# A change to a kernel

A Trainium2 kernel in Tile. Each change is traced through the code before it is run; then its result is given, and at the end why.

## The inputs

From the reference program:

~~~python
D_MODEL = 1024
BATCH = 1
SEQ = 256
DEPTH = 2
N_MIXERS = 2
N_NSA_LAYERS = (DEPTH + 1) // 2
N_DIFF_LAYERS = DEPTH // 2
HEAD_DIM = 64
ROPE_DIM = HEAD_DIM // 4
ROPE_THETA = 500000.0
NSA_HEADS = D_MODEL // HEAD_DIM
NSA_GROUPS = 4
NSA_HPG = NSA_HEADS // NSA_GROUPS
CMP_BLOCK = 32
CMP_STRIDE = 16
CMP_HIDDEN = 2 * HEAD_DIM
SEL_BLOCK = 64
SEL_TOPK = 16
WINDOW = 512
NSA_Q_CHUNK = 64
NSA_Q_W = NSA_HEADS * HEAD_DIM
NSA_KV_W = NSA_GROUPS * HEAD_DIM
NSA_IN = NSA_Q_W + 6 * NSA_KV_W + 3 * NSA_HEADS
DIFF_HEADS = D_MODEL // (2 * HEAD_DIM)
DIFF_V_DIM = 2 * HEAD_DIM
DIFF_W = DIFF_HEADS * 2 * HEAD_DIM
DIFF_IN = 3 * DIFF_W
ATT_BLOCK = 128
D_FF = 4 * D_MODEL
EPS = 1e-6
NEG_INF = -1e30
SEL_FORCE = 1e6
kernel_name = "hybrid_nsa_diffattn_adaln_trunk"
~~~

The reference program's inputs, by name, type and shape:

~~~text
x: float32 [1, 256, 1024]
c: float32 [1, 1024]
positions: int32 [1, 256]
ln_mix_g: float32 [2, 1024]
ln_mlp_g: float32 [2, 1024]
w_ada: float32 [2, 1024, 6144]
b_ada: float32 [2, 6144]
w_mlp_in: float32 [2, 1024, 4096]
w_mlp_out: float32 [2, 4096, 1024]
nsa_w_in: float32 [1, 1024, 2608]
nsa_b_gate: float32 [1, 48]
nsa_q_gain: float32 [1, 64]
nsa_k_gain: float32 [1, 3, 64]
nsa_pe_k: float32 [1, 32, 64]
nsa_w_ck1: float32 [1, 2048, 128]
nsa_w_ck2: float32 [1, 128, 64]
nsa_pe_v: float32 [1, 32, 64]
nsa_w_cv1: float32 [1, 2048, 128]
nsa_w_cv2: float32 [1, 128, 64]
nsa_w_out: float32 [1, 1024, 1024]
diff_w_in: float32 [1, 1024, 3072]
diff_q_gain: float32 [1, 64]
diff_k_gain: float32 [1, 64]
diff_lq1: float32 [1, 64]
diff_lk1: float32 [1, 64]
diff_lq2: float32 [1, 64]
diff_lk2: float32 [1, 64]
diff_subln_g: float32 [1, 128]
diff_w_out: float32 [1, 1024, 1024]
~~~

## The kernel

This version passes the check below. Parts that the changes do not touch are left out, as marked.

~~~python
import math
from contextlib import ExitStack
import concourse.bass as bass
import concourse.tile as tile
from concourse import mybir
from concourse._compat import with_exitstack
F32 = mybir.dt.float32
F32R = mybir.dt.float32r
BF16 = mybir.dt.bfloat16
I32 = mybir.dt.int32
AF = mybir.ActivationFunctionType
ALU = mybir.AluOpType
AX = mybir.AxisListType
PSUM = bass.MemoryType.PSUM
P = 128
D = 1024
KT = D // P
S = 256
DFF = 4096
EPS = 1e-6
# ... lines 21 to 27 left out
def body(ctx: ExitStack, tc: tile.TileContext, a):
    nc = tc.nc
    vec, act, pool, pe = nc.vector, nc.scalar, nc.gpsimd, nc.tensor
    cp = ctx.enter_context(tc.tile_pool(name="cp", bufs=1))
    wp = ctx.enter_context(tc.tile_pool(name="wp", bufs=1))
    tp = ctx.enter_context(tc.tile_pool(name="tp", bufs=1))
    ap_ = ctx.enter_context(tc.tile_pool(name="ap", bufs=1))
# ... lines 35 to 46 stand in the diff
        return w4("z4", F32R).rearrange("p (i s) -> p i s", i=4)
    def small(shape, name, bufs=3, dt=F32):
        return sp.tile(shape, dt, name=name, tag=name, bufs=bufs)
    def split(h, l, src):
        act.copy(h, src)
        vec.tensor_tensor(l, src, h.bitcast(F32), op=ALU.subtract)
    def mm3(out, x, w, start, stop):
        pe.matmul(out, x[0], w[0], start=start, stop=False, skip_group_check=True)
        pe.matmul(out, x[0], w[1], start=False, stop=False, skip_group_check=True)
        pe.matmul(out, x[1], w[0], start=False, stop=stop, skip_group_check=True)
# ... lines 57 to 62 stand in the diff
            f = next(g, None)
            if f is not None:
                yield f
    def chain(*gens):
        for g in gens:
            yield from g
# ... lines 69 to 109 left out
    def run_late(hold):
        while late:
            ada_pe(*late.pop(0), hold, "sc")
    def ada_pe(rs, n, fin, hold, tag="tr"):
        m = n // P
        ps = bank(tag)
        for k in range(KT):
            c = k % 4
            w = rs[k * m // KT].rearrange("p (k n) -> p k n", n=n)[:, k % (KT // m)]
            pe.matmul(ps[32 * c : 32 * c + 32, 0:n], condz[:, k], w, start=k < 4, stop=k >= 4,
                      skip_group_check=True, tile_position=(0, 32 * c))
        acc = tmp()[:, 0:n]
        act.copy(acc, ps[:, 0:n])
        if hold is None:
# ... lines 124 to 129 stand in the diff
            pend.pop(0)()
    def do_unit(u, hold=None):
        kind, i = units[u][0:2]
        if kind == "w":
            flush()
        issue(i + ahead_dma[0])
        r = raws.pop(i)
        if kind == "w":
            n = units[u][2]
            pos["split"] += 1
            hi, lo = halves[0][pos["split"] % len(halves[0])]
            h, l = (w4(x, F32R)[:, 0:n] for x in ("wh", "wl"))
# ... lines 142 to 151 left out
        elif kind == "p":
            n = units[u][3]
            rs = [r] + [raws.pop(i + j) for j in range(1, n // P)]
# ... lines 155 to 158 left out
        else:
            _, _, st, k, fin, with_pool = units[u]
            with tc.high_priority(-50):
# ... lines 162 to 165 left out
                    vec.tensor_scalar(st["acc"], r, c, None, op0=ALU.mult)
                elif with_pool:
                    vec.tensor_scalar(r, r, c, None, op0=ALU.mult)
                    pool.tensor_tensor(st["acc"], st["acc"], r, op=ALU.add)
                else:
                    vec.scalar_tensor_tensor(st["acc"], r, c, st["acc"], op0=ALU.mult, op1=ALU.add)
            if k == KT - 1:
                fin(st["acc"])
    def done_to(u, hold=None):
        while pos["unit"] <= u:
            pos["unit"] += 1
            do_unit(pos["unit"] - 1, hold)
    def use(u, only=False):
        ahead = look[0] if only else 0
        for v in range(u, len(units)):
            if units[v][0] == "w":
# ... lines 182 to 187 stand in the diff
        h, l = done.pop(u)
        return lambda c, w: (h[:, c : c + w], l[:, c : c + w])
    def weave(side, fill):
        for n in side:
            for _ in range(n or 0):
                next(fill, None)
        for _ in fill:
            pass
    first = cp.tile([P, P + 8], F32, name="first")
    ident, invf = first[:, 0:P], first[:, P : P + 8]
    consts = cp.tile([P, 256 + 34 + 8], F32, name="consts")
    stage = [small([P, 512], "qn", 2) for _ in range(2)]
# ... lines 200 to 222 left out
    nhalf = cp.tile([P, 1], F32, name="nhalf")
# ... lines 224 to 231 left out
    def rsqrt_mean(ss, w, shape, name, bufs=3):
        m, r, t = (small(shape, name + c, bufs) for c in "mrt")
        vec.tensor_scalar(m, ss, 1.0 / w, EPS, op0=ALU.mult, op1=ALU.add)
        act.activation(t, m, AF.Ln)
        act.activation(r, t, AF.Exp, scale=-0.5)
        vec.tensor_tensor(t, r, r, op=ALU.mult)
        vec.tensor_tensor(t, t, m, op=ALU.mult)
        vec.tensor_scalar(t, t, -0.5, 1.5, op0=ALU.mult, op1=ALU.add)
        vec.tensor_tensor(r, r, t, op=ALU.mult)
        return r
    warm = bank("sc")
    def keep_warm(n):
        for _ in range(n):
# ... lines 245 to 252 left out
    act.activation(cex, ccol, AF.Exp, scale=-1.0)
    act.preload_act_table_set("trig_and_small")
    vec.tensor_scalar(cex, cex, 1.0, None, op0=ALU.add)
    vec.reciprocal(cex, cex)
    cond = cp.tile([P, 8], F32, name="cond")
    vec.tensor_tensor(cond, ccol, cex, op=ALU.mult)
# ... lines 259 to 269 left out
    gates_row = {}
    def ada_cols_pe(acc, bk=None):
# ... lines 272 to 280 left out
        bk = bank()
# ... lines 282 to 299 left out
    def set_scale(l, m, k0, cs):
        n = cs.shape[1]
        b0 = 48 * l + 24 * m + 8 + k0
        c0 = 96 + 16 * m + 8 * l + k0
# ... lines 304 to 310 left out
    def gate_bias(l, m):
        g = cp.tile([P, D], F32, name="g", tag="g", bufs=1)
        c0 = (2 + 3 * m) * D
# ... lines 314 to 316 left out
        bk = bank()
        pe.matmul(bk, onesP, acc, start=True, stop=True)
        ns = slice(n * 512, (n + 1) * 512)
        vec.tensor_tensor(g[:, ns], bk, g[:, ns], op=ALU.add)
    def fin_gate(l, m):
        def f(acc):
            c0 = (2 + 3 * m) * D
            b = small([P, 256], "gb", 1)
            pool.memset(b, 0.0)
            nc.gpsimd.dma_start(b.rearrange("(c r) n -> c r n", c=4)[:, 0], a["b_ada"][l, c0 : c0 + D].rearrange("(c n) -> c n", c=4))
            bk = bank()
            for c in range(4):
                pe.matmul(bk[32 * c : 32 * c + 32, 0:256], onesP[:, 0:32], acc[:, 256 * c : 256 * c + 256], start=True,
                          stop=True, skip_group_check=True, tile_position=(0, 32 * c))
            row = tmp()[:, 0:256]
            vec.tensor_tensor(row, bk[:, 0:256], b, op=ALU.add)
            d = dp.tile([4, 256], F32, name="grow")
            nc.gpsimd.dma_start(d, row.rearrange("(c r) n -> c r n", c=4)[:, 0])
            g = cp.tile([P, D], F32, name="g", tag="g", bufs=1)
            nc.gpsimd.dma_start(g, d.rearrange("(o c) n -> o (c n)", o=1).to_broadcast([P, D]))
            gates_row[l, m] = g
        return f
    def fin_gate_pe(l, m):
        def f(acc):
            g = gate_bias(l, m)
            for n in range(2):
                gate_half(g, n, acc[:, n * 512 : (n + 1) * 512])
            gates_row[l, m] = g
        return f
    def plan_part_pe(l, m, j, late=False):
        g = {}
        def src(n):
            c0 = (3 * m + j) * D + 512 * n
            return lambda i: [(k2, a["w_ada"][l, 256 * i : 256 * i + 256, c0 : c0 + 512]
                               .rearrange("(k p) n -> p k n", p=P))]
        def fin(n):
            def f(acc, bk=None):
                if j < 2:
                    (set_shift, set_scale)[j](l, m, 4 * n, ada_cols_pe(acc))
                    return
                if n == 0:
                    g[0] = gate_bias(l, m)
                gate_half(g[0], n, acc)
                gates_row[l, m] = g[0]
            return f
        return [lambda n=n: plan_ada_pe(src(n), fin(n), late=late) for n in range(2)]
# ... lines 363 to 365 left out
    w_in = a["nsa_w_in"].rearrange("o (k p) n -> p (o k) n", p=P)
# ... lines 367 to 369 left out
    def plan_rows(src3, c0, parts=((),) * 4):
        us = []
        for i in range(4):
            us.append(plan((k2, src3[:, 2 * i : 2 * i + 2, c0 : c0 + 512])))
            for q in parts[i]:
                q()
        return us
    def plan_nsa_out(f, n, e):
        return plan(*[((lambda r, h=h: k2(r[64 * h : 64 * h + 64])), w_no[f, h, :, 2 * e : 2 * e + 2, n * 512 : (n + 1) * 512])
                      for h in range(2)])
    def plan_diff_out(f, n, e):
        return plan((k2, w_do[:, f, 2 * e : 2 * e + 2, n * 512 : (n + 1) * 512]))
    U = {}
    for k in range(KT):
        plan_first(k)
        U["first", k] = len(units) - 1
# ... lines 386 to 407 stand in the diff
        NB = DFF // 512
        def up(b):
            for f2 in range(2):
                c0 = b * 512 + f2 * 256
                U["up", l, b, f2] = []
                for e in range(2):
                    U["up", l, b, f2].append(plan((k4, w1[:, 4 * e : 4 * e + 4, c0 : c0 + 256])))
                    yield
        def down(b):
            for n in range(2):
                U["dn", l, b, n] = []
# ... lines 419 to 430 left out
        for _ in parts:
            pass
        for _ in down(NB - 1):
# ... lines 434 to 441 left out
    for nm, c0, i in (("q", 0, 0), ("k", 1536, 1), ("q", 512, 1), ("v", 2048, 0), ("v", 2560, 1)):
# ... lines 443 to 478 left out
        bk = bank()
# ... lines 480 to 488 left out
    vec.tensor_scalar(kk, ang, INV2PI, RND, op0=ALU.mult, op1=ALU.add)
    vec.tensor_scalar(kk, kk, RND, None, op0=ALU.subtract)
# ... lines 491 to 494 left out
    vec.tensor_tensor(aab, aab, ang, op=ALU.max)
# ... lines 496 to 515 left out
    for r0, n, src in ((33, 1, a["nsa_q_gain"]), (34, 3, a["nsa_k_gain"].rearrange("o j d -> (o j) d")),
                       (37, 1, a["diff_q_gain"]), (38, 1, a["diff_k_gain"])):
        nc.gpsimd.dma_start(rows[r0 : r0 + n, :].rearrange("p (h d) -> p h d", h=2),
                            src[:, None, :].to_broadcast([n, 2, 64]))
    gbg = cp.tile([P, 128], F32, name="gbg")
    for c0, src in ((0, a["nsa_q_gain"][:, 0:16]), (16, a["nsa_k_gain"][0, 1:2, 0:16]), (32, a["nsa_k_gain"][0, 2:3, 0:16]),
                    (48, a["diff_q_gain"][:, 0:16]), (64, a["diff_k_gain"][:, 0:16]), (80, a["nsa_b_gate"])):
        n = src.shape[1]
# ... lines 524 to 531 stand in the diff
        i = act.activation(hk, hk, AF.Identity, scale=modA[0, 0][:, k : k + 1], bias=modB[0, 0][:, k : k + 1])
        split(hh[:, k], hl[:, k], hk)
        return i
    def kv_products(k):
        wu = [done.pop(u) for u in U["kv", k]]
# ... lines 537 to 540 left out
        for bk, c0 in ((b_kc, 0), (b_vc, 256)):
# ... lines 542 to 544 left out
        for t in range(2):
            ts = slice(t * P, (t + 1) * P)
# ... lines 547 to 554 left out
        for bk, copy in ((b_kc, vec.tensor_copy), (b_vc, act.copy)):
# ... lines 556 to 581 left out
    grot = cp.tile([P, 5], F32, name="grot")
    identb = cp.tile([P, P], BF16, name="identb")
# ... lines 584 to 638 left out
    gq_full, gk0 = cols[:, 33:34], cols[:, 34:35]
    startup.close()
    ctx.enter_context(tc.issue_after(ld_i.ins))
    def rope(q, j, t, nh):
        q2 = q[:, :, 0:16].rearrange("p h (r f) -> p h r f", r=2)
        A = small([P, 8, 2, 8], "ropeA", 1)[:, 0:nh]
        B = small([P, 8, 2, 8], "ropeB", 1)[:, 0:nh]
        for o, cs in ((A, 0), (B, 1)):
            vec.tensor_tensor(o, q2, csg[:, j, cs, t][:, None, :, :].to_broadcast([P, nh, 2, 8]), op=ALU.mult)
        vec.tensor_tensor(q[:, :, 0:8], A[:, :, 0], B[:, :, 1], op=ALU.subtract)
# ... lines 649 to 663 stand in the diff
                for h in range(2):
                    vec.tensor_tensor(qh.rearrange("p (i h) d -> p h i d", h=2)[:, h], src[:, 4 * h : 4 * h + 4],
                                      r[:, 4 * h : 4 * h + 4, None].to_broadcast([P, 4, 64]), op=ALU.mult)
            else:
                vec.tensor_tensor(qh, src, r[:, :, None].to_broadcast([P, nh, 64]), op=ALU.mult)
            qs.append(q)
        yield fill
        if plain is not None:
            for t, q in enumerate(qs):
# ... lines 673 to 676 left out
        for t, q in enumerate(qs):
            rope(q.rearrange("p (h d) -> p h d", d=64), j, t, nh)
        yield fill
        for t, q in enumerate(qs):
            bk = bank()
            for i in range(n // P):
                pe.transpose(bk[:, i * P : (i + 1) * P], q[:, i * P : (i + 1) * P], ident)
            finish(t, bk)
    def to_q4(dst, gain):
        def f(t, bk):
            n = dst.shape[1]
            act.activation(dst[:, :, t * P : (t + 1) * P], bk[:, 0 : n * P].rearrange("p (i s) -> p i s", i=n), AF.Copy,
# ... lines 689 to 695 stand in the diff
            for k in range(KT):
# ... lines 697 to 703 stand in the diff
                for k2 in range(2):
                    k = 2 * e + k2
                    for t in range(2):
                        ts = slice(t * P, (t + 1) * P)
                        mm3(bks[t], (hh[:, k, ts], hl[:, k, ts]), w(k2 * 512, 512), k == 0, k == KT - 1)
# ... lines 709 to 716 stand in the diff
    pool.memset(kcbd, 0.0)
# ... lines 718 to 724 stand in the diff
        for t in range(2):
            gz = small([P, 48], "gz", 2)
            vec.tensor_tensor(gz, b_v[t][:, 256:304], bg, op=ALU.add)
            act.activation(gz, gz, AF.Exp, scale=-1.0)
            vec.tensor_scalar(gz, gz, 1.0, None, op0=ALU.add)
            vec.reciprocal(gates[:, t].rearrange("p h j -> p (h j)"), gz)
            vec.tensor_scalar(gcmp[:, t], gates[:, t, :, 0], rowm[:, t : t + 1], None, op0=ALU.mult)
        yield 0
    def compress():
# ... lines 734 to 750 left out
        vec.tensor_scalar(he, he, 1.0, None, op0=ALU.add)
# ... lines 752 to 754 left out
        tb = bank()
        pe.transpose(tb[:, 0:P], he, ident)
        hid = small([P, 4, 16], "hid", 1)
        vec.tensor_copy(hid.rearrange("p g c -> p (g c)"), tb[:, 0:64])
        hidv = tmp()[:, 0:256].rearrange("p (q i c) -> p q i c", q=2, i=4)
        vec.tensor_copy(hidv, tb[:, 64:P].rearrange("p (q c) -> p q c", q=2)[:, :, None, :].to_broadcast([P, 2, 4, 32]))
        yield 1
        kb = bank()
        for h in range(2):
            pe.matmul(kb[64 * h : 64 * h + 64, 0:32], w2c[0], hid.rearrange("p (gp h) c -> p h gp c", h=2)[:, h],
                      start=True, stop=True, skip_group_check=True)
        sq = small([P, 32], "csq", 1)
        act.activation(sq, kb[:, 0:32], AF.Square)
# ... lines 768 to 774 stand in the diff
        sb = bank()
        pe.matmul(sb[:, 0:32], bdones, sq, start=True, stop=True)
        rr = rsqrt_mean(sb[:, 0:32], 64, [P, 32], "cr", 1)
        for h in range(2):
            ps_ = slice(64 * h, 64 * h + 64)
# ... lines 780 to 782 left out
    zs = []
    def cmp_branch(hf, qC):
        bk = bank()
        for i in range(4):
            pe.matmul(bk[32 * i : 32 * i + 32, 0:256], kcbd[:, hf].rearrange("p h c -> p (h c)"), qC[:, i], start=True,
                      stop=True, skip_group_check=True, tile_position=(0, 32 * i))
        sT = tmp()[:, 0:256]
        act.copy(sT, bk[:, 0:256])
        bk = bank()
        for t in range(2):
            pe.transpose(bk[:, t * P : (t + 1) * P], sT[:, t * P : (t + 1) * P], ident)
        sc = tmp()[:, 0:256].rearrange("p (t e c) -> p t e c", t=2, e=8)
        bv = bk[:, 0:256].rearrange("p (t e c) -> p t e c", t=2, e=8)
        mx = small([P, 2, 8], "cmx", 2)
        for t in range(2):
            vec.tensor_tensor(sc[:, t], bv[:, t], mcmp[:, t][:, None, :].to_broadcast([P, 8, 16]), op=ALU.add)
        vec.reduce_max(mx, sc, axis=AX.X)
        vec.tensor_tensor(sc, sc, mx[:, :, :, None].to_broadcast([P, 2, 8, 16]), op=ALU.subtract)
        act.activation(sc, sc, AF.Exp, scale=0.125)
        sm = small([P, 2, 8], "csm", 2)
        vec.reduce_sum(sm, sc, axis=AX.X)
        vec.reciprocal(sm, sm)
        gv = gcmp[:, :, 8 * hf : 8 * hf + 8].rearrange("p t (h i) -> p t i h", h=2)
        smv = sm.rearrange("p t (i h) -> p t i h", h=2)
        for t in range(2):
            vec.tensor_tensor(smv[:, t], smv[:, t], gv[:, t], op=ALU.mult)
        vec.tensor_tensor(sc, sc, sm[:, :, :, None].to_broadcast([P, 2, 8, 16]), op=ALU.mult)
        yield 1 - hf
        bk = bank()
        for t in range(2):
            pe.transpose(bk[:, t * P : (t + 1) * P], sc[:, t].rearrange("p e c -> p (e c)"), ident)
        pc = small([P, S], "pcT", 2)
        act.copy(pc, bk[:, 0:256])
# ... lines 816 to 941 stand in the diff
        return bks, first(), second()
    def residual(t, c0, cn, bk, g):
        ns = slice(c0, c0 + cn)
        y = tmp()[:, 0:cn]
        vec.tensor_tensor(y, bk, g[:, ns], op=ALU.mult)
        vec.tensor_tensor(xt[:, t, ns], xt[:, t, ns], y, op=ALU.add)
    def prenorm(l, m, t, ss):
        xh = norm_rows(t, ss)
        ts = slice(t * P, (t + 1) * P)
        yield
        for q in range(2):
# ... lines 953 to 956 left out
            for j in range(4):
# ... lines 958 to 962 left out
                act.activation(h4[:, j], bk[:, j * P : (j + 1) * P], AF.Identity, scale=modA[l, m][:, k : k + 1],
                               bias=modB[l, m][:, k : k + 1])
            yield
            qs = slice(4 * q, 4 * q + 4)
            vec.tensor_copy(hh[:, qs, ts], h4)
            vec.tensor_tensor(hl[:, qs, ts], h4, hh[:, qs, ts].bitcast(F32), op=ALU.subtract)
            yield
    def sublayer_end(steps, bks, g, l, m, nxt, hold):
        flush()
        pre = {}
# ... lines 973 to 979 stand in the diff
        for i, (t, n) in enumerate(steps):
            if i < 3:
                done_to(nxt[i])
            else:
                next(pre[0])
            res(t, n)
            if i in (1, 2):
                next(pre[0])
        for _ in pre[0]:
            pass
        done_to(nxt[-1])
# ... lines 991 to 1000 stand in the diff
            s2 = tmp()
            act.activation(s2, r, AF.Square)
            return s2
        def up_first(nb):
            zs = [(z4(), z4()) for _ in range(nb)]
            hid.update(enumerate(zs))
            ws = {}
            def products(b, t):
                ts = slice(t * P, (t + 1) * P)
                if t == 0:
                    ws[b] = [[use(u) for u in U["up", l, b, f2]] for f2 in range(2)]
# ... lines 1012 to 1017 left out
            def back(b, t, s2):
                ts = slice(t * P, (t + 1) * P)
                tb = bank()
# ... lines 1021 to 1023 left out
            prev = None
            for t in range(2):
                for b in range(nb):
# ... lines 1027 to 1029 left out
                    prev = (b, t, s2)
            back(*prev)
        def up(b):
            zh, zl = z4(), z4()
            bks = [bank("sc") for _ in range(2)]
            for f2 in range(2):
                for e, u in enumerate(U["up", l, b, f2]):
                    w = use(u)
                    for k4_ in range(4):
                        k = 4 * e + k4_
                        for f in range(2):
                            mm3(bks[f2][:, f * S : (f + 1) * S], w(k4_ * 256 + f * P, P), (hh[:, k], hl[:, k]),
                                k == 0 and f == 0, k == KT - 1)
                fs = slice(2 * f2, 2 * f2 + 2)
                split(zh[:, fs].rearrange("p f s -> p (f s)"), zl[:, fs].rearrange("p f s -> p (f s)"),
                      relu2(bks[f2]))
            hid[b] = (zh, zl)
# ... lines 1047 to 1053 stand in the diff
            for n in range(2):
                for e, u in enumerate(U["dn", l, b, n]):
                    w = use(u)
                    for t in range(2):
                        down_part(b, zs, t, n, e, w)
        def last():
            zs = hid.pop(NB - 1)
            ws = [[use(u, True) for u in U["dn", l, NB - 1, n]] for n in range(2)]
            for t in range(2):
                for n in range(2):
                    if l == 0 or t * n == 0:
                        for e in range(2):
                            down_part(NB - 1, zs, t, n, e, ws[n][e])
                        yield t, n
# ... lines 1068 to 1080 stand in the diff
        nb = 2
        up_first(nb)
        while held:
            held.pop(0)()
        for b in range(1, NB):
            if b >= nb:
                up(b)
# ... lines 1088 to 1106 stand in the diff
    look[0], ahead_dma[0] = 6, 8
    halves[0] = [(vec.tensor_copy, pool), (act.copy, vec), (act.copy, pool), (act.copy, vec)]
    o4 = [(z4(), z4()) for _ in range(2)]
    lp = small([64, 2], "lp", 1)
    vec.tensor_tensor(lp, cols[0:64, 40:42], cols[0:64, 42:44], op=ALU.mult)
    lps = bank()
    pe.matmul(lps[:, 0:2], onesP[0:64, :], lp, start=True, stop=True)
    le = small([P, 2], "le", 1)
    act.activation(le, lps[:, 0:2], AF.Exp)
    nlam = cp.tile([P, 1], F32, name="nlam")
    vec.tensor_tensor(nlam, le[:, 0:1], le[:, 1:2], op=ALU.subtract)
    vec.tensor_scalar(nlam, nlam, LAM_INIT, -1.0, op0=ALU.add, op1=ALU.mult)
    class Head:
# ... lines 1120 to 1141 stand in the diff
        def trans(s):
            tb = bank()
            for e in range(3):
                pe.transpose(tb[:, e * P : (e + 1) * P], s.pr[:, 0, e * P : (e + 1) * P], ident)
            s.pt = small([P, 384], "pT", 4)
            act.copy(s.pt, tb[:, 0:384])
        def values(s):
            ob = bank()
            hs = slice(s.h * P, (s.h + 1) * P)
            pe.matmul(ob[:, 0:P], s.pt[:, 0:P], vt[0][:, hs], start=True, stop=True)
            pe.matmul(ob[:, P:S], s.pt[:, P : 2 * P], vt[0][:, hs], start=True, stop=False)
            pe.matmul(ob[:, P:S], s.pt[:, 2 * P : 3 * P], vt[1][:, hs], start=False, stop=True)
            sq = tmp()[:, 0:P]
            ss = small([P, 2], "dss")
            for t in range(2):
                act.activation(sq, ob[:, t * P : (t + 1) * P], AF.Square, accum_out=ss[:, t : t + 1])
            m, r = small([P, 2], "dnm2"), small([P, 2], "dnr")
            vec.scalar_tensor_tensor(m, ss, 1.0 / 128, s.cf[:, 1], op0=ALU.mult, op1=ALU.add)
            pool.tensor_tensor(r, m, nhalf.to_broadcast([P, 2]), op=ALU.pow)
            s.on = small([P, 512], "qn", 2)[:, 0:256].rearrange("p (t d) -> p t d", t=2)
            for t in range(2):
                vec.tensor_scalar(s.on[:, t], ob[:, t * P : (t + 1) * P], r[:, t : t + 1], None, op0=ALU.mult)
        def finish(s):
            bk = bank()
            for t in range(2):
                pe.transpose(bk[:, t * P : (t + 1) * P], s.on[:, t], ident)
            oh, ol = (z[:, s.i] for z in o4[s.h // 4])
            act.activation(oh, bk[:, 0:256], AF.Copy, scale=subg)
            vec.scalar_tensor_tensor(ol, bk[:, 0:256], subg, oh.bitcast(F32), op0=ALU.mult, op1=ALU.subtract)
    hs = [Head(h) for h in range(8)]
# ... lines 1172 to 1183 left out
    kTs = [q4(), q4()]
    vt = [w4("vt") for _ in range(2)]
    bk0 = proj_first(U["dk", 0])
    while held:
        held.pop(0)()
    bq0, gq = proj_rows(U["dq", 0])
    weave(head_norms(bk0, 4, 8, to_q4(kTs[0], grot[:, 4:5])), gq)
    bufs = {("q", 0): bq0, ("k", 0): bk0}
    qTs = [q4(), q4()]
    def after(nm, j):
        b = bufs[nm, j]
        if nm == "v":
            return v_evac(j, b)
        i, dst = (4, kTs[j]) if nm == "k" else (3, qTs[j])
# ... lines 1198 to 1204 stand in the diff
    bks, first, second = out_proj(o4, U["do", 0], U["do", 1])
    weave(chain(after(*last), heads("F2 V3 S7 E7 C6 T6 . F3 V4 C7 T7 . F4 V5 . V6 F5 V7 F6 F7")), first)
    sublayer_end(second, bks, (1, 0), 1, 1, U["up", 1, 0, 0] + U["up", 1, 0, 1], held)
    acc, last = mlp(1)
    ov = a["out"].rearrange("o (t p) d -> p (o t) d", p=P)
# ... lines 1210 to 1216 stand in the diff
def shape_constants():
    import numpy as np
    c = np.zeros((P, 384 + 8 + 34 + 8), np.float32)
    c[:, 0:128] = np.eye(P)
    c[:, 128:136] = np.float32(500000.0) ** (-np.arange(0, 16, 2, dtype=np.float32) / np.float32(16))
# ... lines 1222 to 1237 left out
def kernel(**inputs):
# ... lines 1239 to 1243 left out
    def add(name, arr):
# ... lines 1245 to 1255 left out
~~~

## The check

Each version is built for the chip and then run in the instruction-level simulator with its race detector on. The run must end, and the outputs must be finite and agree with the reference within bounds. A version can fail by a data race, a semaphore race, a deadlock, NaN or inf, wrong values, a read of memory that it has not written, or a refusal by the build. The simulator fills memory that was never written with NaN and refuses most reads of bytes that still belong to an earlier tile. Tile gives a tile its slot at its first write; tiles of one tag take their slots in the order in which the code first writes them, while other ready work may be reordered; a deadlock over slots is found when the kernel is built.

## Change 1, to the kernel above

~~~diff
--- before.py
+++ after.py
@@ -35,12 +35,19 @@
     sp = ctx.enter_context(tc.tile_pool(name="sp", bufs=1))
     pp = ctx.enter_context(tc.tile_pool(name="pp", bufs=1, space=PSUM))
     dp = ctx.enter_context(tc.tile_pool(name="dp", bufs=3, space=bass.MemoryType.DRAM))
+    sc_banks = pp.tile([P, 2, 512], F32, name="sc")
+    sc_next = [0]
     def bank(tag="tr"):
-        return pp.tile([P, 512], F32, name=tag, tag=tag, bufs={"acc": 4, "sc": 2, "tr": 2}[tag])
+        if tag == "sc":
+            sc_next[0] += 1
+            return sc_banks[:, sc_next[0] % 2]
+        return pp.tile([P, 512], F32, name=tag, tag=tag, bufs=2)
+    def acc2():
+        return pp.tile([P, 2, 512], F32, name="acc", tag="acc", bufs=2)
     def tmp():
         return tp.tile([P, 512], F32, name="t", tag="t", bufs=6)
     def w4(name, dt=F32):
-        return wp.tile([P, 1024], dt, name=name, tag="w", bufs=32)
+        return wp.tile([P, 1024], dt, name=name, tag="w", bufs=31)
     def q4():
         return w4("q4").rearrange("p (i s) -> p i s", i=4)
     def z4():
@@ -57,6 +64,7 @@
     look, ahead_dma = [3], [16]
     items, units = [], []
     pos = {"dma": 0, "unit": 0, "split": 0}
+    fence = [None]
     halves = [[(act.copy, vec)]]
     def take(g, n):
         for _ in range(n):
@@ -124,6 +132,13 @@
             fin(acc)
         else:
             hold.append(lambda: fin(acc, ps[:, n:]))
+    def ada_steps():
+        hold = []
+        for u in U["ada"]:
+            done_to(u, hold)
+            yield
+            while hold:
+                hold.pop(0)()
     pend = []
     def flush():
         while pend:
@@ -182,6 +197,8 @@
                 ahead += 1
                 if v > u and ahead > look[0] - 1:
                     break
+            if v == fence[0]:
+                break
             done_to(v)
             if only:
                 break
@@ -386,22 +403,19 @@
         U["kv", k] = [plan((lambda r, n=n: r[:, 0:n], w_in[:, k, c0 : c0 + n]), n=n)
                       for c0, n in ((1024, 1024), (2048, 560))]
     U["q", 0] = plan_rows(w_in, 0)
+    U["q", 1] = plan_rows(w_in, 512)
+    U["ada"] = []
     dg = plan_part(0, 0, 2)
-    later = plan_part_pe(0, 1, 0) + plan_part_pe(0, 1, 1)
-    def others(i):
-        if i in (3, 4, 5, 6):
-            later.pop(0)()
-        for _ in take(dg, (0, 1, 1, 1, 2, 2, 2, 2)[i]):
+    for f in plan_part_pe(0, 1, 0) + plan_part_pe(0, 1, 1):
+        for _ in take(dg, 2):
             pass
-    U["q", 1] = plan_rows(w_in, 512, [[lambda i=i: others(i)] for i in range(4)])
-    U["o", 0], U["o", 1] = [], []
-    for n in range(2):
-        for e in range(2):
-            U["o", 0].append(plan_nsa_out(0, n, e))
-            others(4 + 2 * n + e)
-    for n in range(2):
-        for e in range(2):
-            U["o", 1].append(plan_nsa_out(1, n, e))
+        U["ada"].append(len(units) - 1)
+        f()
+        U["ada"].append(len(units) - 1)
+    for _ in dg:
+        pass
+    U["o", 0] = [plan_nsa_out(0, n, e) for n in range(2) for e in range(2)]
+    U["o", 1] = [plan_nsa_out(1, n, e) for n in range(2) for e in range(2)]
     def plan_mlp(l, extra):
         w1 = a["w_mlp_in"][l].rearrange("(k p) n -> p k n", p=P)
         w2 = a["w_mlp_out"][l].rearrange("(f p) n -> p f n", p=P)
@@ -524,8 +538,9 @@
         nc.gpsimd.dma_start(gbg[:, c0 : c0 + n], src.to_broadcast([P, n]))
     for j, n in enumerate(("diff_lq1", "diff_lq2", "diff_lk1", "diff_lk2")):
         nc.gpsimd.dma_start(rows[40 + j : 41 + j, 0:64], a[n])
-    b_kc, b_vc, b_ks = bank("acc"), bank("acc"), bank("acc")
-    b_m = [bank("acc"), bank("sc")]
+    b_c, b_s = acc2(), acc2()
+    b_kc, b_vc, b_ks = b_c[:, 0], b_c[:, 1], b_s[:, 0]
+    b_m = [b_s[:, 1], bank("sc")]
     b_v = [bank("sc"), bank("tr")]
     def modulate(k):
         hk = hf4[k // 4][:, k % 4]
@@ -649,15 +664,17 @@
         vec.tensor_tensor(q[:, :, 8:16], A[:, :, 1], B[:, :, 0], op=ALU.add)
     def head_norms(blocks, j, nh, finish, perm=False, plain=None, fill=1):
         n = nh * 64
-        rs, qs = [], []
-        for b in blocks:
+        qs = []
+        ss, rs = (small([P, 2, nh], f"{c}{nh}", 2) for c in ("hns", "hnr"))
+        for t, b in enumerate(blocks):
             sq = tmp()[:, 0:n]
             act.activation(sq, b, AF.Square)
-            ss = small([P, 8], "hns")[:, 0:nh]
-            vec.reduce_sum(ss, sq.rearrange("p (h d) -> p h d", d=64), axis=AX.X)
-            rs.append(rsqrt_mean(ss, 64, [P, nh], f"hn{nh}"))
+            vec.reduce_sum(ss[:, t], sq.rearrange("p (h d) -> p h d", d=64), axis=AX.X)
+        vec.tensor_scalar(ss, ss, 1.0 / 64, EPS, op0=ALU.mult, op1=ALU.add)
+        pool.tensor_tensor(rs, ss, nhalf[:, :, None].to_broadcast([P, 2, nh]), op=ALU.pow)
         yield fill
-        for b, r in zip(blocks, rs):
+        for t, b in enumerate(blocks):
+            r = rs[:, t]
             q = small([P, 512], "qn", 2)[:, 0:n]
             qh, src = (z.rearrange("p (h d) -> p h d", d=64) for z in (q, b))
             if perm:
@@ -689,7 +706,8 @@
                            scale=gain)
         return f
     def proj_first(us):
-        bks = [bank("acc") for _ in range(2)]
+        b2 = acc2()
+        bks = [b2[:, t] for t in range(2)]
         ws = [use(u) for u in us]
         for t in range(2):
             ts = slice(t * P, (t + 1) * P)
@@ -697,7 +715,8 @@
                 mm3(bks[t], (hh[:, k, ts], hl[:, k, ts]), ws[k // 2](k % 2 * 512, 512), k == 0, k == KT - 1)
         return bks
     def proj_rows(us):
-        bks = [bank("acc") for _ in range(2)]
+        b2 = acc2()
+        bks = [b2[:, t] for t in range(2)]
         def steps():
             for e, u in enumerate(us):
                 w = use(u)
@@ -709,8 +728,10 @@
                 yield
         return bks, steps()
     kT = w4("kT").rearrange("p (b g s) -> p b g s", b=2, g=2)
-    vt = [w4("vt") for _ in range(2)]
-    vcp = [v[:, 512:1024].rearrange("p (g i d) -> p g i d", g=2, i=4) for v in vt]
+    va = cp.tile([P, 2, 8, 65], F32, name="va")
+    pool.memset(va[:, :, :, 64], 1.0)
+    vc = w4("vc").rearrange("p (q e d) -> p q e d", q=2, e=8)
+    vcp = [vc[:, q].rearrange("p (g i) d -> p g i d", g=2) for q in range(2)]
     gates = cp.tile([P, 2, 16, 3], F32, name="gates")
     gcmp = cp.tile([P, 2, 16], F32, name="gcmp")
     kcbd = cp.tile([P, 2, 2, 16], F32, name="kcbd")
@@ -718,7 +739,7 @@
     for br in range(2):
         for t in range(2):
             vps = b_m[t][:, 0:256] if br == 0 else b_v[t][:, 0:256]
-            act.copy(vt[t][:, 256 * br : 256 * br + 256], vps)
+            act.copy(va[:, t, 4 * br : 4 * br + 4, 0:64], vps.rearrange("p (g d) -> p g d", g=4))
     def kv_post():
         yield from head_norms([b_ks[:, 0:256], b_ks[:, 256:512]], 1, 4, to_q4(kT[:, 0], grot[:, 1:2]))
         yield from head_norms([b_m[0][:, 256:512], b_m[1][:, 256:512]], 2, 4, to_q4(kT[:, 1], grot[:, 2:3]))
@@ -768,7 +789,7 @@
         for gp in range(2):
             vb = bank()
             pe.matmul(vb[:, 0:64], hidv[:, gp].rearrange("p i c -> p (i c)"), w2c[1], start=True, stop=True)
-            vec.tensor_tensor(vt[gp][:, 512:1024].rearrange("p (e d) -> p e d", e=8),
+            vec.tensor_tensor(vc[:, gp],
                               vb[:, 0:64][:, None, :].to_broadcast([P, 8, 64]),
                               own[:, :, None].to_broadcast([P, 8, 64]), op=ALU.mult)
         yield 1
@@ -816,126 +837,119 @@
         pcs[hf] = pc
     pcs = {}
     T2 = ((0, slice(0, 128)), (1, slice(128, 384)))
-    def score_banks(q, k, tag):
-        bks = [bank(tag)[:, 0:384] for _ in range(2)]
-        for bk in bks:
-            pe.matmul(bk.rearrange("p (e s) -> p e s", e=3)[:, 0:3:2], identb,
+    def scores(bks, q, k):
+        for h in range(2):
+            pe.matmul(bks[:, h, 0:384].rearrange("p (e s) -> p e s", e=3)[:, 0:3:2], identb,
                       maskb[:, None, :].to_broadcast([P, 2, P]), start=True, stop=False, skip_group_check=True)
         for t, sl in T2:
-            for h, bk in enumerate(bks):
+            for h in range(2):
                 hs = slice(64 * h, 64 * h + 64)
-                pe.matmul(bk[:, sl], q[hs, t * P : (t + 1) * P], k[hs, 0 : (t + 1) * P], start=False, stop=True,
+                pe.matmul(bks[:, h, sl], q[hs, t * P : (t + 1) * P], k[hs, 0 : (t + 1) * P], start=False, stop=True,
                           skip_group_check=True)
-        return bks
     def row_max(bks, nm):
-        for h, bk in enumerate(bks):
-            vec.tensor_reduce(nm[:, h], bk.rearrange("p (e s) -> p e s", e=3), axis=AX.X, op=ALU.max, negate=True)
-        vec.tensor_tensor(nm[:, :, 1], nm[:, :, 1], nm[:, :, 2], op=ALU.min)
-    def exp_rows(bks, pr, nm, sm):
-        for h, bk in enumerate(bks):
+        for t, sl in T2:
+            vec.tensor_reduce(nm[:, t], bks[:, :, sl], axis=AX.X, op=ALU.max, negate=True)
+    def exp_rows(bks, pr, nm, sm=None):
+        for h in range(2):
             for t, sl in T2:
-                act.activation(pr[:, h, sl], bk[:, sl], AF.Exp, bias=nm[:, h, t : t + 1], accum_out=sm[:, h, t : t + 1])
+                kw = {} if sm is None else dict(accum_out=sm[:, t, h : h + 1])
+                act.activation(pr[:, h, sl], bks[:, h, sl], AF.Exp, bias=nm[:, t, h : h + 1], **kw)
     class Pair:
-        def __init__(s, hf, i, qT):
-            s.hf, s.i, s.qT = hf, i, qT
-            s.nm, s.sm = small([P, 2, 2, 3], "nm"), small([P, 2, 2, 2], "sm")
+        def __init__(s, hf, i):
+            s.hf, s.i = hf, i
+            s.nm = small([P, 2, 2, 2], "nm")
             s.pr = ap_.tile([P, 2, 2, 384], F32, name="pr", tag="pr", bufs=2)
             s.pts, s.bks = {}, {}
         def scores(s, br):
-            s.bks[br] = score_banks(s.qT[:, s.i], kT[:, br, s.hf], ("sc", "acc")[br])
+            s.bks[br] = acc2() if br else sc_banks
+            scores(s.bks[br], qTs[s.hf][:, s.i], kT[:, br, s.hf])
             row_max(s.bks[br], s.nm[:, br])
         def exps(s, br):
-            exp_rows(s.bks.pop(br), s.pr[:, br], s.nm[:, br], s.sm[:, br])
-        def norms(s, br):
-            vec.reciprocal(s.sm[:, br], s.sm[:, br])
-        def scale(s, br, h):
-            head = 8 * s.hf + 4 * h + s.i
-            for t, sl in T2:
-                pool.tensor_scalar(s.pr[:, br, h, sl], s.pr[:, br, h, sl], s.sm[:, br, h, t : t + 1],
-                                   gates[:, t, head, 1 + br : 2 + br], op0=ALU.mult, op1=ALU.mult)
-        def trans(s, br, h):
-            tb = bank()
-            for e in range(3):
-                pe.transpose(tb[:, e * P : (e + 1) * P], s.pr[:, br, h, e * P : (e + 1) * P], ident)
-            pt = small([P, 384], "pT", 4)
-            (act.copy, vec.tensor_copy)[h](pt, tb[:, 0:384])
-            s.pts[br, h] = pt
-        def values(s, oh, ol):
-            ob = bank()
-            g0 = 2 * s.hf
+            exp_rows(s.bks.pop(br), s.pr[:, br], s.nm[:, br])
+        def trans(s, br):
+            for h in range(2):
+                tb = bank()
+                for e in range(3):
+                    pe.transpose(tb[:, e * P : (e + 1) * P], s.pr[:, br, h, e * P : (e + 1) * P], ident)
+                pt = small([P, 384], "pT", 4)
+                (act.copy, vec.tensor_copy)[h](pt, tb[:, 0:384])
+                s.pts[br, h] = pt
+        def values(s):
+            ob = acc2()
+            ov = ob[:, :, 0:260].rearrange("p t (e d) -> p t e d", d=65)
             for br in range(2):
                 for h in range(2):
-                    vs = slice(256 * br + 64 * (g0 + h), 256 * br + 64 * (g0 + h) + 64)
-                    pe.matmul(ob[64 * h : 64 * h + 64, 0:256], vt[0][:, vs], s.pts[br, h][:, 0:256], start=br == 0,
-                              stop=False, skip_group_check=True)
-                for h in range(2):
-                    vs = slice(256 * br + 64 * (g0 + h), 256 * br + 64 * (g0 + h) + 64)
-                    pe.matmul(ob[64 * h : 64 * h + 64, P:S], vt[1][:, vs], s.pts[br, h][:, 256:384], start=False,
-                              stop=False, skip_group_check=True)
+                    e = 2 * br + h
+                    g = 4 * br + 2 * s.hf + h
+                    pt = s.pts[br, h]
+                    for t, kt, b in ((0, 0, 0), (1, 0, 1), (1, 1, 2)):
+                        pe.matmul(ov[:, t, e], pt[:, b * P : (b + 1) * P], va[:, kt, g], start=kt == 0 and e == 0,
+                                  stop=kt == t, skip_group_check=True)
+            rs = small([P, 2, 2, 2], "rs")
+            r3 = rs.rearrange("p t b h -> p t (b h)")
+            vec.reciprocal(r3, ov[:, :, :, 64])
+            a0 = 8 * s.hf + s.i
+            vec.tensor_tensor(rs, rs, gates[:, :, a0 : a0 + 5 : 4, 1:3].rearrange("p t h b -> p t b h"), op=ALU.mult)
+            s.on = tmp().rearrange("p (t e d) -> p t e d", t=2, e=4)
+            for t in range(2):
+                vec.tensor_tensor(s.on[:, t], ov[:, t, :, 0:64], r3[:, t, :, None].to_broadcast([P, 4, 64]), op=ALU.mult)
+        def finish(s):
+            bk = bank()
             for h in range(2):
-                pe.matmul(ob[64 * h : 64 * h + 64, 0:256], vcp[s.hf][:, h, s.i], pcs[s.hf], start=False, stop=True,
+                pe.matmul(bk[64 * h : 64 * h + 64, 0:256], vcp[s.hf][:, h, s.i], pcs[s.hf], start=True, stop=False,
                           skip_group_check=True)
-            split(oh[:, s.i], ol[:, s.i], ob[:, 0:256])
-    def pairs(hf, qT, prev=None):
-        for i in range(4):
-            cur = Pair(hf, i, qT)
-            cur.scores(0)
-            yield 0
-            if prev is not None:
-                for h in range(2):
-                    prev.scale(0, h)
-                    prev.trans(0, h)
-            cur.scores(1)
-            cur.exps(0)
-            yield 1 if hf == 0 or i > 0 else 0
-            if prev is not None:
-                for h in range(2):
-                    prev.scale(1, h)
-                    prev.trans(1, h)
-                yield 0
-                prev.values(*o4[prev.hf])
-            cur.exps(1)
-            cur.norms(0)
-            cur.norms(1)
-            prev = cur
-        left.append(prev)
-    def drain(prev):
-        yield 1
-        for br in range(2):
-            for h in range(2):
-                prev.scale(br, h)
-                prev.trans(br, h)
-        yield 1
-        prev.values(*o4[prev.hf])
-    left = []
-    def drain_last():
-        yield from drain(left.pop())
-    def out_proj(o, us0, us1, half=False):
-        bks = [[None, None], [None, None]]
+            for t in range(2):
+                for br in range(2):
+                    pe.matmul(bk[:, t * P : (t + 1) * P], s.on[:, t, 2 * br : 2 * br + 2].rearrange("p e d -> p (e d)"),
+                              ident, start=False, stop=br == 1, skip_group_check=True)
+            split(o4[s.hf][0][:, s.i], o4[s.hf][1][:, s.i], bk[:, 0:256])
+    def pairs():
+        prev = last = None
+        for n in range(9):
+            cur = Pair(n // 4, n % 4) if n < 8 else None
+            if cur:
+                cur.scores(0)
+            if prev:
+                prev.trans(0)
+            yield 1
+            if cur:
+                cur.exps(0)
+                cur.scores(1)
+            if prev:
+                prev.trans(1)
+            yield 1
+            if cur:
+                cur.exps(1)
+            if last:
+                last.finish()
+            if prev:
+                prev.values()
+            yield 1
+            prev, last = cur, prev
+        last.finish()
+    def out_proj(o, us0, us1, by_t=False):
+        bks = [None, None]
         def one(f, n, e, w, t):
-            if bks[t][n] is None:
-                bks[t][n] = bank("acc")
+            if bks[t] is None:
+                bks[t] = acc2()
             for i in (2 * e, 2 * e + 1):
                 ts = slice(t * P, (t + 1) * P)
-                mm3(bks[t][n], (o[f][0][:, i, ts], o[f][1][:, i, ts]), w((i - 2 * e) * 512, 512), f == 0 and i == 0,
+                mm3(bks[t][:, n], (o[f][0][:, i, ts], o[f][1][:, i, ts]), w((i - 2 * e) * 512, 512), f == 0 and i == 0,
                     f == 1 and i == 3)
         def first():
-            for j, u in enumerate(us0):
-                n, e = (j // 2, j % 2) if half else (j % 2, j // 2)
-                if half and n == 1:
-                    break
-                w = use(u)
-                for t in range(2):
-                    one(0, n, e, w, t)
-                yield
+            ws = {}
+            for t0 in range(2 if by_t else 1):
+                for j, u in enumerate(us0):
+                    n, e = (j // 2, j % 2) if by_t else (j % 2, j // 2)
+                    if t0 == 0:
+                        ws[j] = use(u, by_t)
+                    for t in ((t0,) if by_t else range(2)):
+                        one(0, n, e, ws[j], t)
+                    yield
         def second():
-            ws0 = [use(u, True) for u in us0[2:]] if half else []
             ws = [use(u, True) for u in us1]
             for t in range(2):
                 for n in range(2):
-                    if n == 1:
-                        for e, w in enumerate(ws0):
-                            one(0, n, e, w, t)
                     for e in range(2):
                         one(1, n, e, ws[2 * n + e], t)
                     yield t, n
@@ -973,7 +987,7 @@
         def res(t, n):
             if n == 0:
                 pre[t] = small([P, 2, 2], "lnss")
-            residual(t, 512 * n, 512, bks[t][n], gates_row[g])
+            residual(t, 512 * n, 512, bks[t][:, n], gates_row[g])
             sum_sq(t, n, pre[t])
             if n == 1:
                 pre[t] = prenorm(l, m, t, pre[t])
@@ -991,10 +1005,11 @@
         run_late(hold)
         for _ in pre[1]:
             pass
+    tail = []
     def mlp(l):
         NB = DFF // 512
         hid = {}
-        acc = [[bank("acc") for _ in range(2)] for _ in range(2)]
+        acc = [acc2(), acc2()]
         def relu2(bk):
             r = tmp()
             act.activation(r, bk, AF.Relu)
@@ -1047,7 +1062,7 @@
         def down_part(b, zs, t, n, e, w):
             ts = slice(t * P, (t + 1) * P)
             for f in (2 * e, 2 * e + 1):
-                mm3(acc[t][n], (zs[0][:, f, ts], zs[1][:, f, ts]), w((f - 2 * e) * 512, 512), b == 0 and f == 0,
+                mm3(acc[t][:, n], (zs[0][:, f, ts], zs[1][:, f, ts]), w((f - 2 * e) * 512, 512), b == 0 and f == 0,
                     b == NB - 1 and f == 3)
         def down(b):
             zs = hid.pop(b)
@@ -1068,13 +1083,13 @@
                         continue
                     ts = slice(P, S)
                     rest = bank("sc")[:, 0:256]
-                    for c0, out in ((0, acc[1][1][:, 0:256]), (256, rest)):
+                    for c0, out in ((0, acc[1][:, 1, 0:256]), (256, rest)):
                         for f in range(4):
                             mm3(out, (zs[0][:, f, ts], zs[1][:, f, ts]), ws[1][f // 2](f % 2 * 512 + c0, 256),
                                 c0 > 0 and f == 0, f == 3)
                         if c0 == 0:
                             yield t, n
-                    acc[1].append(rest)
+                    tail.append(rest)
                     yield t, 2
         look[0], ahead_dma[0] = 6, 14
         halves[0] = [(act.copy, pool), (act.copy, vec), (act.copy, vec)]
@@ -1088,19 +1103,21 @@
             down(b - 1)
         return acc, last()
     look[0], ahead_dma[0] = 4, 10
-    halves[0] = [(act.copy, pool), (vec.tensor_copy, vec)]
+    halves[0] = [(act.copy, vec)]
+    fence[0] = U["q", 1][3] + 1
     bq0, g0 = proj_rows(U["q", 0])
     cg = compress()
     weave(chain(kv_post(), take(cg, 9)), g0)
     o4 = [(z4(), z4()) for _ in range(2)]
+    qTs, qCs = [q4(), q4()], [q4(), q4()]
+    def queries(bq, hf, fill):
+        return head_norms(bq, 0, 8, to_q4(qTs[hf], grot[:, 0:1]), True, to_q4(qCs[hf], gq_full), fill)
     bq1, g1 = proj_rows(U["q", 1])
-    qT0, qC0 = q4(), q4()
-    weave(chain(head_norms(bq0, 0, 8, to_q4(qT0, grot[:, 0:1]), True, to_q4(qC0, gq_full)), cg, cmp_branch(0, qC0),
-                pairs(0, qT0)), g1)
-    qT1, qC1 = q4(), q4()
+    weave(chain(queries(bq0, 0, 1), cg, cmp_branch(0, qCs[0])), g1)
+    prs = pairs()
+    weave(take(prs, 24), chain(queries(bq1, 1, 0), cmp_branch(1, qCs[1]), ada_steps()))
     bks, first, second = out_proj(o4, U["o", 0], U["o", 1], True)
-    weave(chain(head_norms(bq1, 0, 8, to_q4(qT1, grot[:, 0:1]), True, to_q4(qC1, gq_full), 0), cmp_branch(1, qC1),
-                pairs(1, qT1, left.pop()), drain_last()), first)
+    weave(prs, first)
     sublayer_end(second, bks, (0, 0), 0, 1, U["up", 0, 0, 0] + U["up", 0, 0, 1], held)
     acc, last = mlp(0)
     sublayer_end(last, acc, (0, 1), 1, 0, U["dk", 0], held)
@@ -1120,22 +1137,22 @@
         def __init__(s, h):
             s.h, s.i = h, h % 4
         def scores(s):
-            s.nm, s.sm = small([P, 2, 3], "dnm", 4), small([P, 2, 2], "dsm", 4)
+            s.nm, s.sm = small([P, 2, 2], "dnm", 4), small([P, 2, 2], "dsm", 4)
             s.cf = small([P, 2, 2], "dcf", 4)
             if s.h % 2 == 0:
                 s.two = ap_.tile([P, 2, 2, 384], F32, name="pr", tag="pr", bufs=2)
             else:
                 s.two = hs[s.h - 1].two
             s.pr = s.two[:, s.h % 2]
-            s.bks = score_banks(qTs[s.h // 4][:, s.i], kTs[s.h // 4][:, s.i], "sc")
-            row_max(s.bks, s.nm)
+            scores(sc_banks, qTs[s.h // 4][:, s.i], kTs[s.h // 4][:, s.i])
+            row_max(sc_banks, s.nm)
         def exps(s):
-            exp_rows(s.bks, s.pr, s.nm, s.sm)
+            exp_rows(sc_banks, s.pr, s.nm, s.sm)
         def combine(s):
             r, e = s.cf[:, 0], s.cf[:, 1]
-            vec.reciprocal(r, s.sm[:, 1])
-            vec.scalar_tensor_tensor(r, r, nlam, s.sm[:, 0], op0=ALU.mult, op1=ALU.mult)
-            vec.scalar_tensor_tensor(e, s.sm[:, 0], EPS, s.sm[:, 0], op0=ALU.mult, op1=ALU.mult)
+            vec.reciprocal(r, s.sm[:, :, 1])
+            vec.scalar_tensor_tensor(r, r, nlam, s.sm[:, :, 0], op0=ALU.mult, op1=ALU.mult)
+            vec.scalar_tensor_tensor(e, s.sm[:, :, 0], EPS, s.sm[:, :, 0], op0=ALU.mult, op1=ALU.mult)
             for t, sl in T2:
                 vec.scalar_tensor_tensor(s.pr[:, 0, sl], s.pr[:, 1, sl], r[:, t : t + 1], s.pr[:, 0, sl],
                                          op0=ALU.mult, op1=ALU.add)
@@ -1198,7 +1215,7 @@
         return head_norms(b, i, 8, to_q4(dst, grot[:, i : i + 1]))
     last = "q", 0
     for nm, j, side in (("k", 1, ""), ("q", 1, ". S0 E0 . S1 C0 T0 E1"), ("v", 0, "S2 C1 T1 E2 . S3 C2 T2 E3"),
-                        ("v", 1, "C3 T3 S4 . V0 S5 E4 . F0 V1 C4 T4 E5 . V2 F1 S6 E6 C5 T5")):
+                        ("v", 1, "C3 T3 S4 E4 . V0 S5 . F0 V1 C4 T4 E5 . V2 F1 S6 E6 C5 T5")):
         bufs[nm, j], g = proj_rows(U["d" + nm, j])
         weave(chain(after(*last), heads(side)), g)
         last = nm, j
@@ -1210,7 +1227,7 @@
     flush()
     for t, n in last:
         c0, cn = (768, 256) if n == 2 else (512 * n, 512)
-        residual(t, c0, cn, acc[t][n], gates_row[1, 1])
+        residual(t, c0, cn, tail[0] if n == 2 else acc[t][:, n], gates_row[1, 1])
         if (t, n) == (1, 1):
             cn = 256
         (nc.scalar if n == 2 else nc.sync).dma_start(ov[:, t, c0 : c0 + cn], xt[:, t, c0 : c0 + cn])
~~~

### Trace

1. The hunks, in the diff's order.
- Pools: one permanent `sc_banks` [P,2,512], `acc2()` pairs with bufs=2, `bank` reduced to `tr`; tag `w` goes 32 to 31.
- `fence`, `ada_steps`, and a break in `use`.
- Planning: `U["ada"]` replaces `others`/`later`; `U["o",*]` are planned plainly.
- `b_c`, `b_s` pairs replace separate `acc` banks.
- `head_norms`: `ss`, `rs` of [P,2,nh] and a Pool `pow`.
- `proj_first`/`proj_rows` use `acc2`.
- `va` [P,2,8,65] with a ones column, `vc`, and the writes of both.
- `scores`, `row_max`, `exp_rows`, `Pair`, `pairs`, `out_proj` are rewritten.
- `res`, `mlp`, `tail`, the driver, `Head` layouts, the side string, the final residual.

2. PSUM space. `sc` is 2×2 KiB = 2 banks, `acc` is 2 slots × 2 banks = 4, `tr` is 2. That is 8 of 8, and a bank starts at each `[:, t]`, so no matmul output crosses a bank.

3. SBUF. `va` adds 2·8·65·4 = 4160 B and one `w` slot removes 4096 B: +64. Before, `hns` took 3·32 and the m/r/t tiles 9·32 + 9·32 (the [P,4] slots are padded to 32 B), 672 B; now 2·64·2 + 2·32·2 = 384 B. `nm` falls by 96 and `rs` replaces `sm` at equal size. The net is not growth.

4. Does the round robin of `sc` alias two live values? `warm` is the first printed user, and `b_m[1]`, `b_v[0]` are consecutive calls, so they differ. `up` takes two in a row, also distinct. The old tag had two slots, so at most two values were live. The new exposure is `sc_banks` used whole by `scores` while something takes `bank("sc")` before `exps`. In the attention weave the fill is `queries`, `cmp_branch` and `ada_steps`; the first two call `bank()`, which is `tr`, and `ada_pe` defaults to `tr`. Only `run_late` passes `"sc"`, and it is called in `sublayer_end`. Nothing printed lands between.

5. `Head` needs each E before the next S now. The strings read S0 E0, S1 E1, S2 E2, S3 E3, `S4 E4 . V0 S5`, then `E5` before `S6 E6`, then S7 E7. The old order `S5 E4` would have overwritten head 4's scores; the moved E4 closes that.

6. `row_max` reads both banks: `bks[:, :, sl]` is [P,2,128] then [P,2,256], result `nm[:, t]` [P,2]. `exp_rows` takes `nm[:, t, h : h + 1]`, the same layout. Could ACT read a bank while the second reduction reads it? The Trainium skill's PSUM page makes any two engines on one bank and quadrant a collision, reads included. All accesses belong to one tile, and Tile serializes same-bank pairs of engines within a tensor.

7. `Pair.values` accumulation. For bank t the first matmul is e=0, kt=0 with start=True; e=1..3 start False at columns 65e..65e+64. On the skill's PSUM page first_mm clears the whole bank's bits, so the other groups' first matmul overwrites and, for t=1, kt=1 adds. Trip e=0: t0 start, t1 start, t1 adds. Trip e=3: columns 195..259, within 260. No second start hits an open group.

8. Indices. Transposed block b=0 is (t0,k0), b=1 (t1,k0), b=2 (t1,k1), as the triple says. `g = 4*br + 2*hf + h` matches the copy into `va[:, t, 4*br : 4*br+4, 0:64]`. Column 64 is memset to 1, so `ov[:, :, :, 64]` is the exp sum, always positive since the diagonal is kept. Gates: a0 max 11, slice 11:16:4 gives 11 and 15; permuted to t,b,h, matching `rs`. Each DVE op has at most one PSUM tensor input.

9. `finish`. Two start=True matmuls go to partitions 0..63 and 64..127: quadrants 0,1 and 2,3, so neither clears the other. The identity matmuls then add `on` transposed, rows (h d), which is the old layout of `o4`. `vc[:, gp]` is written [P,8,64] in `compress`, finished in the first weave before any `finish`.

10. Is `qTs[1]` or `pcs[1]` read before it is written? `pairs` yields 3 ones per trip, so 12 fill steps precede `Pair(1,0).scores` at n=4. `queries(bq1)` has a few yields (three printed, four lines hidden) and `cmp_branch` one printed. `pcs[1]` is first read at n=6, after at least 18 steps. `ada_steps` has 8 yields, and `weave` drains the remaining fill anyway. Written in time.

11. Slot cycles on `acc`. bq0 needs `b_c` released, whose copies lie before; bq1 needs `b_s`, whose reads in `kv_post` finish in the first weave. During trips n=0,1 `bq1` may hold one slot; `scores(1)` takes the other and `exps(1)` frees it before `values` asks. One free slot is enough. At n=8 `first` with by_t touches only t0=0 for its first four steps, and only two steps precede `prev.values()`; so `bks[0]` plus `ob` make two. `bks[1]` follows after `ob` is read.

12. The tail of `pairs`: `take(prs, 24)` stops at the third yield of n=7; resuming runs n=8 and the final `last.finish()`. `second` reads `o4[1]` only after `weave(prs, first)` ends.

13. Other tags. `pr`: current and previous, 2 slots. `pT`: four live per pair, 4 slots, consumed in `values`. `tmp`: `s.on`, an ada `acc`, `sc` of `cmp_branch` and brief `sq`; below 6. Tag `w` loses one slot and also one tile (two `vt` become one `vc`); `first` holds 4 weights, eight halves, released before `second`. The raw tiles' tag is left out, so a full sum cannot be formed.

14. `fence` is the unit after `U["q",1][3]`; look-ahead from q stops there, and later calls start beyond it. The `dg` units precede `U["o",0]` and `ada_steps` runs them, so `gates_row[0,0]` is ready before `residual`. Is a held `fin(acc, ps[:, 512:])` trouble? The printed `fin` ignores `bk`.

15. `head_norms`: both `ss[:, t]` are written before the scale and `pow`; Pool sees only SBUF operands. `nhalf`'s fill lies among left-out lines beside its creation; `Head` relies on it as the exponent for its own inverse root.

16. `combine` reads `sm[:, :, 0]` and `[:, :, 1]`, matching the new `sm[:, t, h]`. `tail[0]` is appended before the yield of `(1, 2)`, which alone reads it.

17. The riskiest new access is the shared `sc_banks` rewritten by each `scores`; it is closed by `exps` preceding the next `scores` in code, and by Tile's tracking of one tile. No fault was found; the forecast is a pass, with the unprinted slot count as the residue.

Verdict before the run: it passes the check (chance of passing: 82 in 100).

### Result

The version passed the check. It also gave the right result on a Trainium2 chip.

## Why change 1 passed

A near version produced NaN or inf:

~~~text
NonfiniteError: dt.float32@sc_75_set:[[1024, 128], [1, 128]]_acted has 3 nonfinite elements, 0.018310546875%
~~~

From that version to this one:

~~~diff
--- before.py
+++ after.py
@@ -1216,5 +1216,5 @@
     last = "q", 0
     for nm, j, side in (("k", 1, ""), ("q", 1, ". S0 E0 . S1 C0 T0 E1"), ("v", 0, "S2 C1 T1 E2 . S3 C2 T2 E3"),
-                        ("v", 1, "C3 T3 S4 . V0 S5 E4 . F0 V1 C4 T4 E5 . V2 F1 S6 E6 C5 T5")):
+                        ("v", 1, "C3 T3 S4 E4 . V0 S5 . F0 V1 C4 T4 E5 . V2 F1 S6 E6 C5 T5")):
         bufs[nm, j], g = proj_rows(U["d" + nm, j])
         weave(chain(after(*last), heads(side)), g)
~~~

`sc_banks` is now one permanent tile, and every `Head.scores` rewrites it with `scores(sc_banks, ...)`. Nothing makes a new scores call wait for an `exps` of the earlier head that is written after it, because Tile keeps the accesses to one tile in the order written. That order must therefore put each E before the next S. The line that does so is `"C3 T3 S4 E4 . V0 S5 . F0 V1 C4 T4 E5 ..."`.

The near version had `S4 . V0 S5 E4`. There `S5` overwrites the banks first, and `E4` then computes exp of head 5's scores with head 4's `s.nm` as bias. Where head 5's score is far above head 4's row maximum, the exp very likely overflows.

The message fits: `sc_75_set` has partition step 1024 = 2·512, the row of `sc_banks`. Its 128 by 128 view is the t=0 slice of `T2` in one bank, and `_acted` suggests the activation. Three of 16384 elements are 0.0183%.

The old kernel had the same `S5 E4` text. It was protected because `score_banks` took two fresh `bank("sc")` tiles, so head 5's tiles had to wait for head 4's slots. The rule comes from the code together with Tile's handling of slots: reusing one tile gives no slot wait.

The trace in hindsight. The forecast was right. Step 5 decided it, naming `S4 E4` and saying the old `S5 E4` order would overwrite head 4's scores; step 17 ranked it as the riskiest access. Recounted: `va` 4160 B, 672 B against 384 B in the norms, columns 195..259, 12 fill steps before n=4, two `first` steps before `prev.values()`. The pass settles the doubts left by unprinted lines: the raw-tile slot total in step 13, the fill of `nhalf` in step 15, the `ada_pe` tag in step 4, the hidden lines of `queries` in step 10. Step 13's "below 6" for `tmp` was an estimate.

To carry over. When a change replaces per-call tiles of a tag with one permanent tile, check every written schedule, strings included, for a rewrite placed before the previous value's last read: the slot wait that used to hold it back is gone.
